# A change to a kernel

A Trainium2 kernel in raw Bass. Each change is traced through the code before it is run; then its result is given, and at the end why.

## The inputs

From the reference program:

~~~python
D_MODEL = 1024
BATCH = 1
SEQ = 1024
DEPTH = 1
CHUNK = 64
HG_HEADS = 4
HG_DK = 128
HG_DV = 128
HG_QK_W = HG_HEADS * HG_DK
HG_V_W = HG_HEADS * HG_DV
ATT_HEADS = 8
ATT_KV_HEADS = 2
ATT_GROUP = ATT_HEADS // ATT_KV_HEADS
ATT_DH = 64
ATT_Q_W = ATT_HEADS * ATT_DH
ATT_KV_W = ATT_KV_HEADS * ATT_DH
WINDOW = 128
WINDOW_CHUNKS = WINDOW // CHUNK
MIX_W = HG_V_W + ATT_Q_W
IN_WIDTHS = (HG_QK_W, HG_QK_W, HG_V_W, HG_V_W, ATT_Q_W, ATT_KV_W, ATT_KV_W)
IN_DIM = sum(IN_WIDTHS)
IN_SPLITS = tuple(sum(IN_WIDTHS[:i + 1]) for i in range(len(IN_WIDTHS) - 1))
N_BUCKETS = 32
MAX_DISTANCE = 128
N_GROUPS = 4
EXPERTS_PER_GROUP = 8
N_EXPERTS = N_GROUPS * EXPERTS_PER_GROUP
TOP_K = 2
D_EXPERT = 512
EXPERT_BLOCK = 256
ALPHA = (2.0 * DEPTH) ** 0.25
BETA = (8.0 * DEPTH) ** -0.25
EPS = 1e-5
kernel_name = "hybrid_hgrn2_swa_sink_hmoe_block"
_drawn_inputs = setup_inputs
def setup_inputs(seed: int = 0) -> dict:
    key = jax.random.key(seed)
    ks = jax.random.split(key, 24)
    L, D = DEPTH, D_MODEL
    def nrm(k, shape, scale):
        return jax.random.normal(k, shape, jnp.float32) * scale
    col_scale = jnp.concatenate([
        jnp.ones((2 * HG_QK_W,), jnp.float32), jnp.full((HG_V_W,), BETA, jnp.float32),
        jnp.ones((HG_V_W + ATT_Q_W + ATT_KV_W,), jnp.float32), jnp.full((ATT_KV_W,), BETA, jnp.float32)])
    return {
        "x": nrm(ks[0], (BATCH, SEQ, D), 1.0),
        "c": nrm(ks[1], (BATCH, D), 1.0),
        "w_in": nrm(ks[2], (L, D, IN_DIM), D ** -0.5) * col_scale,
        "b_in": nrm(ks[3], (L, IN_DIM), 0.02),
        "w_out": nrm(ks[4], (L, MIX_W, D), MIX_W ** -0.5) * BETA,
        "hg_lower": nrm(ks[5], (L + 1, HG_QK_W), 1.0),
        "hg_norm": 1.0 + nrm(ks[6], (L, HG_DV), 0.02),
        "attn_sinks": nrm(ks[7], (L, ATT_HEADS), 0.5),
        "rel_bias": nrm(ks[8], (N_BUCKETS, ATT_HEADS), 0.5),
        "ada_w": nrm(ks[9], (L, D, 6 * D), 0.5 * D ** -0.5),
        "ada_b": nrm(ks[10], (L, 6 * D), 0.02),
        "ln1_g": 1.0 + nrm(ks[11], (L, D), 0.02),
        "ln1_b": nrm(ks[12], (L, D), 0.02),
        "ln2_g": 1.0 + nrm(ks[13], (L, D), 0.02),
        "ln2_b": nrm(ks[14], (L, D), 0.02),
        "w_group": nrm(ks[15], (L, D, N_GROUPS), D ** -0.5),
        "b_group": nrm(ks[16], (L, N_GROUPS), 0.01),
        "w_sub": nrm(ks[17], (L, D, N_EXPERTS), D ** -0.5),
        "b_sub": nrm(ks[18], (L, N_EXPERTS), 0.01),
        "w1": nrm(ks[19], (L, N_EXPERTS, D, D_EXPERT), D ** -0.5),
        "w3": nrm(ks[20], (L, N_EXPERTS, D, D_EXPERT), D ** -0.5) * BETA,
        "w2": nrm(ks[21], (L, N_EXPERTS, D_EXPERT, D), D_EXPERT ** -0.5) * BETA,
    }
def setup_inputs(seed=0):
    import zlib
    import numpy as np
    out = dict(_drawn_inputs(seed))
    spreads = {}
    factors = {'b_in': 8.0,
     'hg_lower': 8.0,
     'hg_norm': 38.069,
     'attn_sinks': 64.0,
     'rel_bias': 8.0,
     'ada_b': 7.154,
     'ln1_g': 7.925,
     'ln1_b': 8.016,
     'ln2_g': 7.618,
     'ln2_b': 7.876,
     'b_group': 64.0,
     'b_sub': 64.0,
     'w_group': 5.041,
     'w_sub': 5.306,
     'w1': 4.964,
     'w3': 4.593,
     'w2': 4.613}
    for name, (base, spread) in spreads.items():
        noise = np.random.default_rng([zlib.crc32(name.encode()), seed]).standard_normal(out[name].shape)
        drawn = base * np.exp(spread * noise) if base else spread * noise
        out[name] = __import__('jax').numpy.asarray(drawn.astype(out[name].dtype))
    for name, factor in factors.items():
        out[name] = (out[name] * factor).astype(out[name].dtype)
    return out
~~~

## The kernel

This version passes the check below. Parts that the changes do not touch are left out, as marked.

~~~python
from contextlib import ExitStack
import numpy as np
import concourse.bass as bass
from concourse import mybir
P = 128
D = 1024
T = 1024
KD = D // P
NT = T // P
CHUNK = 64
HEADS = 4
HALF = 512
UNITS = HEADS * 2
LEVELS = [32, 16, 8, 4, 2, 1]
AH = 8
KVH = 2
GRP = 4
DH = 64
BAND = 192
# ... lines 20 to 23 left out
BLK = 64
NE = 32
MAX_BLOCKS = 2 * T // BLK + NE
MAX_EXPERT = T // BLK
# ... lines 28 to 30 left out
SLOT = 4096
OUTS = [((1, 1024, 1024), "float32")]
def block_kernel(nc, x, c, w_in, b_in_row, b_in_cols, w_out, hg_lower_cols, hg_norm, attn_sinks, rel_bias,
                 ada_w, ada_b, ln1_g, ln1_b, ln2_g, ln2_b, w_group, b_group, w_sub, b_sub, w1, w3, w2,
# ... lines 35 to 38 left out
    with ctx:
        def sb(name, shape, dt=f32):
            return ctx.enter_context(nc.sbuf_tensor(name, shape, dt))
        def sem(name):
            return ctx.enter_context(nc.semaphore(name))
        ring = sb("ring", [P, 6 * SLOT])
        hx = sb("hx", [P, NT * D])
        area = sb("area", [P, 17792])
        cf = sb("cf", [P, 2 * P + MAX_BLOCKS + MAX_EXPERT + NT])
# ... lines 48 to 50 left out
        keep = sb("keep", [P, HALF], mybir.dt.bfloat16)
# ... lines 52 to 55 left out
        def slot(s):
            return ring[:, s * SLOT:(s + 1) * SLOT]
        mixT = ring[:, 4 * SLOT:6 * SLOT].rearrange("p (m t) -> p m t", m=8)
        hT = hx[:, :].rearrange("p (k t) -> p k t", k=KD)
        x2 = hx[:, :].rearrange("p (t d) -> p t d", t=NT)
        ident, tri = cf[:, 0:128], cf[:, 128:256]
        iota = cf[:, 2 * P:2 * P + MAX_BLOCKS]
        thresholds = cf[:, 2 * P + MAX_BLOCKS:2 * P + MAX_BLOCKS + MAX_EXPERT]
        token_id = cf[:, 2 * P + MAX_BLOCKS + MAX_EXPERT:]
        cut = [0]
        def part(n):
            cut[0] += n
            assert cut[0] <= 17792, cut[0]
            return area[:, cut[0] - n:cut[0]]
        vtok = part(NT * 640).rearrange("p (t v) -> p t v", t=NT)
        kT = part(T)
        bias = part(AH * BAND).rearrange("p (h k) -> p h k", h=AH)
        sa_all = [part(64 + GRP * BAND) for _ in range(2)]
        ptp = part(GRP * CHUNK)
        pto = part(GRP * P)
        hg0 = cut[0]
        sg, fbuf, bcum, kbuf, score, qdec, kdec = (part(HALF) for _ in range(7))
        qbuf = [part(HALF) for _ in range(2)]
        ebuf = [part(HALF) for _ in range(2)]
        xbuf = [part(HALF) for _ in range(2)]
        state = part(8 * P).rearrange("p (c v) -> p c v", c=8)
        kdT, sq, rms = sa_all[0][:, 0:HALF], sa_all[1][:, 0:HALF], pto
        cut[0] = hg0
        xin = [part(D) for _ in range(2)] + [ring[:, 4 * SLOT + t * D:4 * SLOT + (t + 1) * D] for t in range(NT - 2)]
        xn = [part(D) for _ in range(2)]
        acc = [part(HALF) for _ in range(2)]
        adarow = part(2048)
# ... lines 88 to 91 left out
        hirow = part(HALF)
        onehot = sa_all[1][:, 0:DIFFS]
        rowbuf = pto
        cut[0] = 0
        gt1 = part(D)
        g1, b1 = part(D), part(D)
        xr = [part(D) for _ in range(2)]
        rbuf = [part(D) for _ in range(2)]
        h2T = [part(D) for _ in range(2)]
        wr = part(KD * 36).rearrange("p (k n) -> p k n", k=KD)
        br = part(36)
        lg = part(NT * 36).rearrange("p (t n) -> p t n", t=NT)
        oh = part(2 * NT * NE).rearrange("p (c t e) -> p c t e", c=2, t=NT)
        ohsum = part(NT * NE).rearrange("p (t e) -> p t e", t=NT)
        before = part(9 * NE).rearrange("p (t e) -> p t e", t=9)
        pos = part(NT * NE).rearrange("p (t e) -> p t e", t=NT)
        prod = part(2 * NT * NE)
        counted = part(NE * MAX_EXPERT).rearrange("p (e m) -> p e m", e=NE)
        blkcmp = part(MAX_BLOCKS * NE).rearrange("p (b e) -> p b e", b=MAX_BLOCKS)
        row_oh = part(2 * NT * BLK).rearrange("p (n r) -> p n r", r=BLK)
        blk_oh = part(2 * NT * MAX_BLOCKS).rearrange("p (n j) -> p n j", j=MAX_BLOCKS)
        cnt, nblk, bend, bstart, cend, shift, padding = (part(NE) for _ in range(7))
# ... lines 114 to 120 stand in the diff
        def bit(*shape):
            n = int(np.prod(shape))
            at[0] += n
            assert at[0] <= 1024
            v = small[:, at[0] - n:at[0]]
            if len(shape) == 2:
                v = v.rearrange("p (a b) -> p a b", a=shape[0])
# ... lines 128 to 160 left out
        nblki = sb("nblki", [P, NE], i32)
        bendi = sb("bendi", [P, NE], i32)
        row0i = sb("row0i", [P, MAX_BLOCKS], i32)
        slot_tok = sb("slot_tok", [P, MAX_BLOCKS + 2], i32)
        pick = sb("pick", [P, 1], i32)
        ps = ctx.enter_context(nc.psum_tensor("ps", [P, 8 * 512], f32))
        def bank(b, n=1):
            return ps[:, b * 512:(b + n) * 512]
        diffs_d = nc.dram_tensor("diffs_d", [P, AH, DIFFS], f32).ap()
        gates_d = nc.dram_tensor("gates_d", [2, D], f32).ap()
        n2_d = nc.dram_tensor("n2_d", [T, D], f32).ap()
        y_d = nc.dram_tensor("y_d", [2 * T + BLK, D], f32).ap()
        piece_in = [sem(f"piece_in{s}") for s in range(5)]
        consts_in, cols_in, rows_in, x_in = sem("consts_in"), sem("cols_in"), sem("rows_in"), [sem(f"x_in{t}") for t in range(NT)]
        set_up, filled = sem("set_up"), sem("filled")
        cond_in, cond_e, cond_ready = sem("cond_in"), sem("cond_e"), sem("cond_ready")
        xn_ready, xt_done, xt_evac = sem("xn_ready"), sem("xt_done"), sem("xt_evac")
        ada_summed, mod_done, mod_taken, mod_read, row_out = sem("ada_summed"), sem("mod_done"), sem("mod_taken"), sem("mod_read"), sem("row_out")
        lowexp = sem("lowexp")
        rel_rows, trep_done, trep_read, diffs_out, bias_in, bias_ready = (
            sem("rel_rows"), sem("trep_done"), sem("trep_read"), sem("diffs_out"), sem("bias_in"), sem("bias_ready"))
        v_done, v_evac = sem("v_done"), sem("v_evac")
        z_done, z_act, z_dve, z_sig, q_dec = (sem(n) for n in ("z_done", "z_act", "z_dve", "z_sig", "q_dec"))
        var_ready, rstd_ready, rms_ready = sem("var_ready"), sem("rstd_ready"), sem("rms_ready")
        o_scaled = sem("o_scaled")
        h_ready, xv_evac = sem("h_ready"), sem("xv_evac")
        row_ready, sa_clear = sem("row_ready"), sem("sa_clear")
        s_done, s_shift, p_exp, p_ready, pt_done, pt_evac, o_done, o_evac, sa_read = (sem(n) for n in (
            "s_done", "s_shift", "p_exp", "p_ready", "pt_done", "pt_evac", "o_done", "o_evac", "sa_read"))
        f_ready, lf_ready, scanned, e_in, e_out, x_ready, gram_done, gram_read = (sem(n) for n in (
            "f_ready", "lf_ready", "scanned", "e_in", "e_out", "x_ready", "gram_done", "gram_read"))
        dec_out, kd_in, kd_out, kd_ready, kdt_done, kdt_evac, u_done, st_ready, ho_done, sq_ready, ms_done, head_out = (
            sem(n) for n in ("dec_out", "kd_in", "kd_out", "kd_ready", "kdt_done", "kdt_evac", "u_done", "st_ready",
                             "ho_done", "sq_ready", "ms_done", "head_out"))
        mix_done, mix_read, xr_in, r_in, n2_ready, n2_out, t2_done, t2_evac, rt_done, rt_read = (
            sem("mix_done"), sem("mix_read"), [sem("xr_in0"), sem("xr_in1")], sem("r_in"), sem("n2_ready"),
# ... lines 197 to 203 stand in the diff
        hid_ready, ht_evac = [sem("hid_ready0"), sem("hid_ready1")], [sem("ht_evac0"), sem("ht_evac1")]
        silu_out, ht_done, y_done, y_scaled, y_out = (sem(n) for n in ("silu_out", "ht_done", "y_done", "y_scaled", "y_out"))
        blocks_out, ys_in = sem("blocks_out"), [sem(f"ys_in{t}") for t in range(NT)]
        fin_rows, x2_scaled = sem("fin_rows"), sem("x2_scaled")
        nmr_ready, applied, gained, fin_ready, fin_out = (sem(n) for n in ("nmr_ready", "applied", "gained", "fin_ready", "fin_out"))
        v_chain, a_chain, p_chain = sem("v_chain"), sem("a_chain"), sem("p_chain")
        held = {0: ["ada0", "kv", "wo0"], 1: ["ada1", "aq", "hq"], 2: ["ada2", "hi", "hg"],
                3: ["ada3", "ada4", "ada6", "ada8", "ada10", "hf", "wo1"], 4: ["ada5", "ada7", "ada9", "ada11"]}
        place = {n: (s, i + 1) for s, names in held.items() for i, n in enumerate(names)}
# ... lines 213 to 219 stand in the diff
        def view(name, n=512):
            return slot(place[name][0])[:, 0:KD * n].rearrange("p (k f) -> p k f", k=KD)
        def halves(buf, w):
            v = buf.rearrange("p (n two w) -> p n two w", two=2, w=w)
            return v[:, :, 0, :], v[:, :, 1, :]
        w_in_v = w_in[0].rearrange("(p k) n -> p k n", p=P)
        ada_v = ada_w[0].rearrange("(p k) n -> p k n", p=P)
        block = ctx.enter_context(nc.Block())
        @block.sync
        def _(sp):
            def load(name, src, dst):
                s, n = place[name]
                sp.dma_start(dst, src).then_inc(piece_in[s], 16)
# ... lines 233 to 236 left out
            for n in range(4):
                for t in (2 * n, 2 * n + 1):
                    sp.dma_start(xin[t], x[0, t * P:(t + 1) * P, :]).then_inc(x_in[t], 16)
                if n == 1:
                    sp.wait_ge(rows_in, 16 * 6)
                load_ada(n)
            sp.wait_ge(ada_summed, 1)
            load_z("kv", 256)
            sp.wait_ge(ada_summed, 2)
            load_z("aq")
            sp.wait_ge(ada_summed, 3)
            load_z("hi")
            sp.wait_ge(ada_summed, 4)
            load_ada(4)
            sp.wait_ge(xn_ready, NT)
            load_ada(5)
            for n in range(6, 12):
                sp.wait_ge(ada_summed, n - 1)
                load_ada(n)
            sp.wait_ge(z_done, Z0)
            load_z("hq")
            sp.wait_ge(ada_summed, 11)
            load_z("hf")
            sp.wait_ge(v_done, NT)
            load_z("hg")
            load("wo0", w_out[0, 0:512, :].rearrange("(m p) n -> p m n", p=P), slot(0).rearrange("p (m n) -> p m n", m=4))
            sp.wait_ge(z_done, Z_ALL - 2)
            wo1 = slot(3).rearrange("p (m n) -> p m n", m=4)
            for g in range(KVH):
# ... lines 266 to 275 stand in the diff
            sp.wait_ge(mix_done, NT)
# ... lines 277 to 291 stand in the diff
            nc.gpsimd.memset(keep[:], 1.0).then_inc(filled, 1)
            nc.gpsimd.memset(slot_tok[:, MAX_BLOCKS:], 0).then_inc(set_up, 1)
            nc.gpsimd.memset(eps, EPS)
            nc.gpsimd.memset(mean[:], 1.0 / P).then_inc(set_up, 1)
            pool.wait_ge(filled, 1)
            nc.gpsimd.memset(keep[:].rearrange("p (c s) -> p c s", s=CHUNK)[:, :, 0:1], 0.0).then_inc(set_up, 1)
            pool.wait_ge(set_up, 4)
# ... lines 299 to 301 left out
            skewed = bass.AP(tensor=diffs_d.tensor, offset=P - 1, ap=[[AH * DIFFS - 1, P], [DIFFS, AH], [1, BAND]])
# ... lines 303 to 306 left out
            for b in range(2):
                pool.wait_ge(n2_out[b], 16 * NT // 2)
            def gather():
                nc.gpsimd.indirect_dma_start(
                    out=xg[0:BLK, :], out_offset=None, in_=n2_d,
                    in_offset=bass.IndirectOffsetOnAxis(ap=pick[0:BLK, 0:1], axis=0)).then_inc(xg_in, 16)
            pool.wait_ge(plan_ready, 1)
            total = pool.value_load(bendi[0:1, NE - 1:NE], min_val=1, max_val=MAX_BLOCKS)
# ... lines 315 to 317 left out
            nc.gpsimd.tensor_copy(pick[0:BLK], slot_tok[0:BLK, 0:1]).then_inc(pick_ready, 1)
            pool.wait_ge(pick_ready, 1)
            gather()
            with pool.Fori(0, total) as j:
                pool.wait_ge(xg_t, j + 1)
                nc.gpsimd.tensor_copy(pick[0:BLK], slot_tok[0:BLK, bass.ds(j + 1, 1)]).then_inc(pick_ready, 1)
                pool.wait_ge(pick_ready, picks)
                pool.reg_add(picks, picks, 1)
                gather()
            pool.wait_ge(blocks_out, 1)
            for t in range(NT):
                for ch, buf in enumerate((ya, yb)):
# ... lines 330 to 335 stand in the diff
        @block.scalar
        def _(act):
            n_link = [0]
            def link(ins):
                n_link[0] += 1
                ins.then_inc(a_chain, 1)
                act.wait_ge(a_chain, n_link[0])
# ... lines 343 to 352 left out
            def sigmoid(z, col, dst, sem_out):
                act.wait_ge(z_done, z + 1)
                nc.scalar.activation(dst, bank(z % 2), ACT.Exp, bias=nbcols[:, col:col + 1], scale=-1.0).then_inc(z_act, 1)
                act.wait_ge(z_act, z + 1)
                link(nc.scalar.activation(dst, dst, ACT.Ln, bias=ones[:, 0:1]))
                nc.scalar.activation(dst, dst, ACT.Exp, scale=-1.0).then_inc(sem_out, 1)
# ... lines 359 to 363 left out
            for kind in (0, 1, 3, 4):
                act.dma_start(adac[:, kind, :], ada_b[0, kind * D:(kind + 1) * D].rearrange("(p k) -> p k", p=P)).then_inc(cols_in, 16)
# ... lines 366 to 368 left out
            act.dma_start(sink, attn_sinks.broadcast_to([P, AH])).then_inc(rows_in, 16)
            act.dma_start(hirow, b_in_row[:, 0:HALF].broadcast_to([P, HALF])).then_inc(rows_in, 16)
            act.dma_start(carry, b_in_row[:, HALF:640].broadcast_to([P, P])).then_inc(rows_in, 16)
            act.dma_start(rel_src[0:32], rel_bias).then_inc(rows_in, 16)
            for i, kind in enumerate((2, 5)):
                act.dma_start(adarow[0:1, i * D:(i + 1) * D], ada_b[0:1, kind * D:(kind + 1) * D]).then_inc(rows_in, 16)
# ... lines 375 to 391 left out
            for z in range(Z0):
                act.wait_ge(z_done, z + 1)
                half = z % 2
                dst = kT[:, half * HALF:(half + 1) * HALF] if z < 2 else mixT[:, 4 + (z - 2) // 2, half * HALF:(half + 1) * HALF]
# ... lines 396 to 399 left out
                nc.scalar.activation(dst, bank(z % 2), ACT.Identity, bias=bcols[:, col:col + 1]).then_inc(z_act, 1)
# ... lines 401 to 422 left out
            def gate_z(n):
                period, which = n // 3, n % 3
                h, half = period // 2, period % 2
                dst = (sg, qbuf[period % 2], mixT[:, h, half * HALF:(half + 1) * HALF])[which]
# ... lines 427 to 430 left out
                sigmoid(Z0 + n, (4, 0, 12)[which] + h, dst, z_sig)
# ... lines 432 to 481 left out
            for dst, src in ((gt1, gates_d[0:1, :]), (g1, ln1_g), (b1, ln1_b)):
                act.dma_start(dst, src.broadcast_to([P, D])).then_inc(r_in, 16)
# ... lines 484 to 487 left out
            act.dma_start(br[:, 0:NG], b_group.broadcast_to([P, NG])).then_inc(r_in, 16)
            act.dma_start(br[:, NG:36], b_sub.broadcast_to([P, NE])).then_inc(r_in, 16)
            for t in range(NT):
# ... lines 491 to 494 left out
                act.dma_start(n2_d[t * P:(t + 1) * P, :], rbuf[t % 2]).then_inc(n2_out[t % 2], 16)
# ... lines 496 to 498 left out
                if t >= 2:
                    act.wait_ge(rt_done, t - 1)
                for k in range(KD):
                    last = nc.scalar.activation(h2T[t % 2][:, k * P:(k + 1) * P], bank(4, 2)[:, k * P:(k + 1) * P],
                                                ACT.Identity, bias=modc[:, 3, k:k + 1], scale=modc[:, 4, k:k + 1])
                last.then_inc(t2_evac, 1)
            act.wait_ge(rexp_in, 1)
# ... lines 506 to 517 stand in the diff
                for k in range(KD):
                    last = nc.scalar.activation(xT[:, k * BLK:(k + 1) * BLK], bank(0)[:, k * BLK:(k + 1) * BLK],
                                                ACT.Identity, bias=modc[:, 3, k:k + 1], scale=modc[:, 4, k:k + 1])
                last.then_inc(xT_evac, 1)
            nc.scalar.preload_act_table(ACT.Silu)
            evac_block(1)
            act.wait_ge(rows_ready, 1)
            total = act.value_load(bendi[0:1, NE - 1:NE], min_val=1, max_val=MAX_BLOCKS)
            with act.Fori(0, total) as j:
                row = act.value_load(row0i[0:1, bass.ds(j, 1)], min_val=0, max_val=2 * T)
                for half in range(2):
                    f = slice(half * 2 * P, (half + 1) * 2 * P)
                    act.wait_ge(gu_done[half], j + 1)
                    nc.scalar.activation(sl[BLK:P, f], bank(2 + half)[0:BLK, 0:2 * P], ACT.Silu).then_inc(silu_out, 1)
                evac_block(j + 2)
                act.wait_ge(y_scaled, j + 2)
# ... lines 534 to 539 stand in the diff
                    root(t % 2)
                if t:
                    act.wait_ge(nmr_ready, t)
                    nc.scalar.activation(ya[t - 1], ya[t - 1], ACT.Identity, bias=nmr[:, (t - 1) % 2, :],
                                         scale=rstd[:, (t - 1) % 2, :]).then_inc(applied, 1)
            for t in range(NT):
                act.wait_ge(fin_ready, t + 1)
                act.dma_start(out[0, t * P:(t + 1) * P, :], ya[t]).then_inc(fin_out, 16)
            act.wait_ge(fin_out, 16 * NT)
        @block.vector
        def _(dve):
# ... lines 551 to 557 left out
            def normalise(src, dst, s, done=None):
                V.bn_stats(stats[:, s, 0:6], src[:, 0:512])
                link(V.bn_stats(stats[:, s, 6:12], src[:, 512:1024]))
# ... lines 561 to 564 left out
                ins = V.tensor_scalar(dst, src, mv[:, s, 0:1], rstd[:, s, :], ALU.subtract, ALU.mult)
# ... lines 566 to 600 left out
            def lower_bounds():
                dve.wait_ge(cols_in, 16 * 7)
                link(V.tensor_tensor(lowd, lowc[:, 0, :], lowc[:, 1, :], ALU.max))
                V.tensor_tensor(lowc, lowc, lowd[:, None, :].broadcast_to([P, 2, HEADS]), ALU.subtract).then_inc(lowexp, 1)
# ... lines 605 to 610 left out
            def take_mod(n):
# ... lines 612 to 616 left out
                link(V.tensor_tensor(acc[half].rearrange("p (g k) -> p g k", k=KD),
                                     bank(2 + half).rearrange("p (g k) -> p g k", k=KD),
                                     ident[:, half * 64:(half + 1) * 64, None].broadcast_to([P, 64, KD]), ALU.mult))
# ... lines 620 to 627 left out
            V.tensor_copy(cond_wide, cond[:, :, None].broadcast_to([P, KD, P])).then_inc(cond_ready, 1)
# ... lines 629 to 636 left out
            V.tensor_copy(relb[0:32, :].rearrange("b (h m) -> b h m", h=AH),
                          rel_src[0:32, :, None].broadcast_to([32, AH, P])).then_inc(rel_rows, 1)
# ... lines 639 to 672 left out
            def attn_shift(n):
# ... lines 674 to 676 left out
                src = bank(2, 2).rearrange("p (h k) -> p h k", h=GRP)[:, :, lo:BAND]
# ... lines 678 to 680 left out
                V.scalar_tensor_tensor(v, src, DH ** -0.5, bias[:, g * GRP:(g + 1) * GRP, lo:], ALU.mult, ALU.add).then_inc(sa_read, 1)
# ... lines 682 to 684 left out
                V.tensor_tensor(v, v, mx[:, n % 2, :, None].broadcast_to([P, GRP, BAND - lo]), ALU.subtract)
                V.tensor_tensor(esink[:, n % 2, :], sink[:, g * GRP:(g + 1) * GRP], mx[:, n % 2, :], ALU.subtract).then_inc(s_shift, 1)
            def attn_divide(n):
# ... lines 688 to 694 left out
                V.tensor_tensor(v, v, rden[:, n % 2, :, None].broadcast_to([P, GRP, BAND - lo]), ALU.mult).then_inc(p_ready, 1)
            def level_exponent(u, lv):
# ... lines 697 to 699 left out
                ref = lo[:, :, w - 1:w].broadcast_to([P, HALF // (2 * w), w])
# ... lines 701 to 704 left out
            def level_factors(u, lv):
                w = LEVELS[lv]
                klo, _ = halves(kbuf, w)
                _, qhi = halves(qbuf[u % 2], w)
# ... lines 709 to 715 left out
            def take_gram(u, s):
# ... lines 717 to 719 left out
                if s == 0:
                    if u:
                        dve.wait_ge(ho_done, u)
                    V.tensor_tensor(sc, g.rearrange("p (i t) -> p i t", i=4), ident[:, None, :].broadcast_to([P, 4, P]), ALU.mult).then_inc(gram_read, 1)
                else:
                    dve.wait_ge(gram_read, 7 * u + s)
                    w = LEVELS[s - 1]
                    V.copy_predicated(sc.rearrange("p i (n two w) -> p i n two w", two=2, w=w)[:, :, :, 1, :],
                                      masks[:, s * P:(s + 1) * P].rearrange("p (n two w) -> p n two w", two=2, w=w)[:, None, :, 1, :]
                                      .broadcast_to([P, 4, P // 2 // w, w]),
                                      g[:, 0:2 * P].rearrange("p (i n w) -> p i n w", i=4, w=w)).then_inc(gram_read, 1)
            def gate_z(n):
                z, ph, phalf = Z0 + n, n // 6, (n // 3) % 2
                dst = qbuf[phalf] if n % 3 == 1 else mixT[:, ph, phalf * HALF:(phalf + 1) * HALF]
                col = (0 if n % 3 == 1 else 12) + ph
                dve.wait_ge(z_sig, n + 1)
                V.scalar_tensor_tensor(dst, bank(z % 2), bcols[:, col:col + 1], dst, ALU.add, ALU.mult).then_inc(z_dve, 1)
# ... lines 737 to 746 left out
            def head_norm(u):
                dve.wait_ge(rms_ready, u + 1)
                dve.wait_ge(z_dve, 2 * u + 2)
                g = mixT[:, u // 2, (u % 2) * HALF:(u % 2 + 1) * HALF]
# ... lines 751 to 766 left out
            for period in range(UNITS + 1):
                u = period - 1
                h = u // 2
                for part3 in range(3):
# ... lines 771 to 775 left out
                    if part3 == 0:
# ... lines 777 to 784 left out
                        V.tensor_tensor(kdec.rearrange("p (c s) -> p c s", s=CHUNK),
                                        b3[:, :, CHUNK - 1:CHUNK].broadcast_to([P, 8, CHUNK]), b3, ALU.subtract).then_inc(kd_in, 1)
# ... lines 787 to 820 left out
            def take_logits(t):
# ... lines 822 to 829 left out
                pt = prod[:, 0:NE].rearrange("p (e g) -> p e g", g=NG)
                link(V.tensor_tensor(pt, lg[:, t, NG:36].rearrange("p (g e) -> p e g", g=NG),
                                     oh4[:, t, None, :].broadcast_to([P, EPG, NG]), ALU.mult))
# ... lines 833 to 838 left out
            for t in range(NT):
                dve.wait_ge(mix_done, t + 1)
                dve.wait_ge(xr_in[t % 2], 16 * (t // 2 + 1))
                if t >= 2:
                    dve.wait_ge(n2_out[t % 2], 16 * (t // 2))
# ... lines 844 to 856 left out
            V.tensor_tensor(gexp, lg[:, :, 0:NG], gmax[:, :, 0:1].broadcast_to([P, NT, NG]), ALU.subtract).then_inc(rexp_in, 1)
            V.tensor_tensor(ex, emax[:, :, 1], emax[:, :, 0], ALU.subtract).then_inc(rexp_in, 1)
            for ch in range(2):
                link(V.tensor_copy(eidx[:, ch, :], eix[:, :, ch]))
                link(V.scalar_tensor_tensor(eid[:, ch, :], gsel, float(EPG), eidx[:, ch, :], ALU.mult, ALU.add))
                link(V.tensor_tensor(oh[:, ch], iota[:, None, 0:NE].broadcast_to([P, NT, NE]),
                                     eid[:, ch, :, None].broadcast_to([P, NT, NE]), ALU.is_equal))
# ... lines 864 to 870 left out
            link(V.tensor_copy(cnt, bank(1)[:, 0:NE]))
            link(V.tensor_tensor(counted, cnt[:, :, None].broadcast_to([P, NE, MAX_EXPERT]),
                                 thresholds[:, None, :].broadcast_to([P, NE, MAX_EXPERT]), ALU.is_gt))
            link(V.tensor_reduce(nblk, counted, AX.X, ALU.add))
            link(V.tensor_scalar(nblk, nblk, 1.0, None, ALU.max))
            link(V.tensor_tensor_scan(bend, ones[:, 0:NE], nblk, 0.0, ALU.mult, ALU.add))
            link(V.tensor_tensor_scan(cend, ones[:, 0:NE], cnt, 0.0, ALU.mult, ALU.add))
            link(V.tensor_tensor(bstart, bend, nblk, ALU.subtract))
            link(V.tensor_tensor(cend, cend, cnt, ALU.subtract))
            link(V.scalar_tensor_tensor(shift, bstart, float(BLK), cend, ALU.mult, ALU.subtract))
            link(V.tensor_tensor(pos, bank(0)[:, 0:NT * NE].rearrange("p (t e) -> p t e", t=NT),
                                 cend[:, None, :].broadcast_to([P, NT, NE]), ALU.add))
# ... lines 883 to 888 left out
            for ch in range(2):
                ins = V.tensor_tensor(pv[:, ch], oh[:, ch], shift[:, None, :].broadcast_to([P, NT, NE]), ALU.mult)
# ... lines 891 to 894 left out
            link(V.tensor_scalar(bitsi[:], sloti[:], BLK - 1, None, ALU.bitwise_and))
            link(V.tensor_copy(rowf, bitsi[:]))
            link(V.tensor_tensor(slotf, slotf, rowf, ALU.subtract))
            link(V.tensor_scalar(blkf, slotf, 1.0 / BLK, None, ALU.mult))
            flat = (lambda v: v.rearrange("p c t -> p (c t)"))
            V.tensor_tensor(row_oh, iota[:, None, 0:BLK].broadcast_to([P, 2 * NT, BLK]),
                            flat(rowf)[:, :, None].broadcast_to([P, 2 * NT, BLK]), ALU.is_equal)
            link(V.tensor_tensor(blk_oh, iota[:, None, :].broadcast_to([P, 2 * NT, MAX_BLOCKS]),
                                 flat(blkf)[:, :, None].broadcast_to([P, 2 * NT, MAX_BLOCKS]), ALU.is_equal))
            for ch in range(2):
                half = blk_oh[:, ch * NT:(ch + 1) * NT, :]
                ins = V.tensor_tensor(half, half, token_id[:, :, None].broadcast_to([P, NT, MAX_BLOCKS]), ALU.mult)
            ins.then_inc(slots_ready, 1)
            V.tensor_copy(nblki[0:1], nblk[0:1])
            V.tensor_copy(bendi[0:1], bend[0:1]).then_inc(plan_ready, 1)
            dve.wait_ge(table_done, 1)
            V.tensor_copy(slot_tok[0:BLK, 0:MAX_BLOCKS], bank(2)[0:BLK, 0:MAX_BLOCKS]).then_inc(table_ready, 1)
            link(V.scalar_tensor_tensor(padding[0:1], nblk[0:1], float(BLK), cnt[0:1], ALU.mult, ALU.subtract))
            link(V.tensor_tensor(blkcmp[0:1], iota[0:1, :, None].broadcast_to([1, MAX_BLOCKS, NE]),
                                 bend[0:1, None, :].broadcast_to([1, MAX_BLOCKS, NE]), ALU.is_ge))
            link(V.tensor_tensor(blkcmp[0:1], blkcmp[0:1], padding[0:1, None, :].broadcast_to([1, MAX_BLOCKS, NE]), ALU.mult))
            link(V.tensor_reduce(row0f[0:1], blkcmp[0:1], AX.X, ALU.add))
            link(V.scalar_tensor_tensor(row0f[0:1], iota[0:1], float(BLK), row0f[0:1], ALU.mult, ALU.subtract))
            V.tensor_copy(row0i[0:1], row0f[0:1]).then_inc(rows_ready, 1)
            dve.wait_ge(rexp_out, 2)
            link(V.tensor_reduce(psel, gexp, AX.X, ALU.add))
            link(V.tensor_scalar(den, ex, 1.0, None, ALU.add))
# ... lines 922 to 928 stand in the diff
            with dve.Fori(0, total) as j:
                for half in range(2):
                    f = slice(half * 2 * P, (half + 1) * 2 * P)
                    dve.wait_ge(silu_out, j * 2 + 1 + half)
                    V.tensor_tensor(hid[BLK:P, f], sl[BLK:P, f], bank(2 + half)[BLK:P, 0:2 * P], ALU.mult).then_inc(hid_ready[half], 1)
                for half in range(2):
                    dve.wait_ge(ht_done, j * 2 + 1 + half)
                    V.tensor_copy(hidT[:, half * P:(half + 1) * P], bank(4 + half)[:, 0:P]).then_inc(ht_evac[half], 1)
                dve.wait_ge(y_done, j + 1)
                dve.wait_ge(y_out, j * 32 + 16)
                V.tensor_tensor(yo, bank(6), gt2, ALU.mult).then_inc(y_scaled, 1)
            dve.wait_ge(y_out, total * 32 + 16)
            dve.wait_ge(xg_in, total * 16 + 16)
            V.memset(stats[:, 0, 0:1], 0.0).then_inc(blocks_out, 1)
            dve.wait_ge(x2_scaled, NT)
            dve.wait_ge(blocks_out, 1)
# ... lines 945 to 959 left out
            def gain(t):
                dve.wait_ge(applied, t + 1)
                V.tensor_tensor(ya[t], ya[t], g2, ALU.mult).then_inc(gained, 1)
# ... lines 963 to 971 left out
        def _(pe):
            M = nc.tensor.matmul
            def transposes(src, dst, n, step):
                v = src.rearrange("p (d k) -> p k d", k=step)
                for k in range(n):
                    last = nc.tensor.transpose(dst[:, k * P:(k + 1) * P], v[:, k, :], ident)
# ... lines 978 to 984 left out
            def reduce_mod(n):
                pe.wait_ge(ada_summed, n + 1)
                kind, half = n // 2, n % 2
                if kind in (2, 5):
# ... lines 989 to 991 left out
                    M(bank(3), lhsT=ones[:], rhs=acc[n % 2], start=True, stop=False)
                    last = M(bank(3), lhsT=ones[0:1, :], rhs=adarow[0:1, r * 512:(r + 1) * 512], start=False, stop=True)
                else:
                    v = acc[n % 2].rearrange("p (m k) -> p k m", k=KD)
                    for k in range(KD):
                        last = M(bank(2)[half * 64:half * 64 + 64, kind * KD + k:kind * KD + k + 1],
                                 lhsT=v[:, k, :], rhs=ones[:, 0:1], start=True, stop=True)
                last.then_inc(mod_done, 1)
            def product_mod(n):
# ... lines 1001 to 1005 left out
                for k in range(KD):
                    last = M(bank(2 + n % 2), lhsT=cond_wide[:, k, :], rhs=view(f"ada{n}")[:, k, :], start=(k == 0), stop=(k == KD - 1))
                last.then_inc(mod_done, 1)
            def bias_row(h):
                if h >= 2:
                    pe.wait_ge(trep_read, h - 1)
                M(bank(h % 2)[:, 0:DIFFS], lhsT=relb[0:32, h * P:(h + 1) * P], rhs=onehot[0:32, :], start=True, stop=True).then_inc(trep_done, 1)
# ... lines 1013 to 1033 left out
            def z_steps(z, stationary, half, ks):
                for k in ks:
                    last = M(bank(z % 2), lhsT=stationary[:, k], rhs=hT[:, k, half * HALF:(half + 1) * HALF],
# ... lines 1037 to 1052 left out
            def attn_scores(n):
# ... lines 1054 to 1058 left out
                for j in range(GRP):
                    last = M(bank(2, 2)[:, j * 256 + lo:j * 256 + BAND],
# ... lines 1061 to 1063 left out
            def attn_transpose(n):
# ... lines 1065 to 1069 left out
                for j in range(GRP):
                    last = nc.tensor.transpose(bank(4)[:, j * P:(j + 1) * P], p[:, 128 + j * BAND:256 + j * BAND], ident)
                if i:
                    for j in range(GRP):
                        last = nc.tensor.transpose(bank(5)[:, j * CHUNK:(j + 1) * CHUNK], p[0:CHUNK, j * BAND:j * BAND + P],
                                                   ident[0:CHUNK, 0:CHUNK])
                last.then_inc(pt_done, 1)
            def attn_values(n):
# ... lines 1078 to 1082 left out
                last = M(o, lhsT=vtok[:, i, 512 + base:512 + base + DH], rhs=pto, start=True, stop=(i == 0))
                if i:
                    last = M(o.rearrange("p (j t) -> p j t", j=GRP)[:, :, 0:CHUNK],
# ... lines 1086 to 1088 left out
            def gram(u, s):
# ... lines 1090 to 1100 left out
                for i in range(4):
                    rhs = b[:, i * P:(i + 1) * P]
                    if s:
                        _, rhs = halves(rhs, LEVELS[s - 1])
                    last = M(bank(4 + s % 2)[:, i * n:(i + 1) * n], lhsT=a[:, i * P:(i + 1) * P], rhs=rhs,
                             start=True, stop=True)
                last.then_inc(gram_done, 1)
            def decayed_keys(u):
# ... lines 1109 to 1111 left out
                for i in range(4):
                    last = nc.tensor.transpose(bank(2)[:, i * P:(i + 1) * P], kdec[:, i * P:(i + 1) * P], ident)
                last.then_inc(kdt_done, 1)
            def state_updates(u):
                h, half = u // 2, u % 2
                pe.wait_ge(kdt_evac, u + 1)
                for cc in range(8):
                    i, r = cc // 2, (cc % 2) * CHUNK
                    last = M(bank(2 + cc % 2)[:, i * P:(i + 1) * P], lhsT=kdT[r:r + CHUNK, i * P:(i + 1) * P],
                             rhs=vtok[r:r + CHUNK, half * 4 + i, h * P:(h + 1) * P], start=True, stop=True)
                last.then_inc(u_done, 1)
            def head_product(u):
# ... lines 1124 to 1129 left out
                for i in range(4):
                    o = bank(6)[:, i * P:(i + 1) * P]
                    M(o, lhsT=vtok[:, half * 4 + i, h * P:(h + 1) * P], rhs=score[:, i * P:(i + 1) * P], start=True, stop=False,
                      skip_group_check=True)
                    for cc in (2 * i, 2 * i + 1):
                        last = M(bank(6)[:, cc * CHUNK:(cc + 1) * CHUNK], lhsT=state[:, cc, :], rhs=qdec[:, cc * CHUNK:(cc + 1) * CHUNK],
                                 start=False, stop=True, skip_group_check=True)
                last.then_inc(ho_done, 1)
            def mean_square(u):
# ... lines 1139 to 1141 left out
                M(bank(7), lhsT=mean[:], rhs=sq, start=True, stop=True).then_inc(ms_done, 1)
            arrived(pe, "hi")
            for i in range(NT):
                for step in range(2):
# ... lines 1146 to 1151 left out
                    for k in range(4 * step, 4 * step + 4):
                        M(bank(i % 2), lhsT=hT[:, k, i * P:(i + 1) * P], rhs=view("hi")[:, k, :], start=(k == 0), stop=(k == KD - 1))
                    if step:
                        for k in range(KD):
                            last = M(bank(6 + i % 2)[:, 0:P], lhsT=hT[:, k, i * P:(i + 1) * P], rhs=view("kv", 256)[:, k, P:2 * P],
# ... lines 1157 to 1198 left out
            wo = [slot(s).rearrange("p (m n) -> p m n", m=4) for s in (0, 3)]
# ... lines 1200 to 1204 left out
            def route(t):
# ... lines 1206 to 1209 left out
                for k in range(KD):
                    last = M(bank(6 + t % 2)[:, 0:36], lhsT=h2T[t % 2][:, k * P:(k + 1) * P], rhs=wr[:, k, :],
                             start=(k == 0), stop=(k == KD - 1))
                last.then_inc(rt_done, 1)
            for t in range(NT):
                if t >= 2:
                    pe.wait_ge(mix_read, t - 1)
                for half in range(2):
                    for m in range(8):
                        last = M(bank(2 * (t % 2) + half), lhsT=mixT[:, m, t * P:(t + 1) * P],
                                 rhs=wo[m // 4][:, m % 4, half * HALF:(half + 1) * HALF], start=(m == 0), stop=(m == 7))
# ... lines 1221 to 1229 left out
            M(bank(0)[:, 0:NT * NE], lhsT=tri, rhs=ohsum, start=True, stop=False)
            M(bank(0)[:, 0:NT * NE], lhsT=ones[:], rhs=before[:, 0:NT, :], start=False, stop=True)
            M(bank(1)[:, 0:NE], lhsT=ones[:], rhs=before[:, NT, :], start=True, stop=True).then_inc(ranked, 1)
            pe.wait_ge(slots_ready, 1)
            for n in range(2 * NT):
                last = M(bank(2)[0:BLK, 0:MAX_BLOCKS], lhsT=row_oh[:, n, :], rhs=blk_oh[:, n, :], start=(n == 0), stop=(n == 2 * NT - 1))
            last.then_inc(table_done, 1)
            pe.wait_ge(plan_ready, 1)
            blocks = pe.alloc_register("blocks")
            arrivals = pe.alloc_register("arrivals")
            gated = [pe.alloc_register(f"gated{half}") for half in range(2)]
            for counter in (blocks, *gated):
                pe.reg_mov(counter, 1)
            pe.reg_mov(arrivals, 32)
            def transpose_tokens():
                v = xg[0:BLK, :].rearrange("p (d k) -> p k d", k=KD)
                for k in range(KD):
                    last = nc.tensor.transpose(bank(0)[:, k * BLK:(k + 1) * BLK], v[:, k, :], ident[0:BLK, 0:BLK])
# ... lines 1248 to 1290 stand in the diff
    f[:, :P] = np.eye(P)
    f[:, P:2 * P] = i[:, None] < i[None, :]
    f[:, 2 * P:2 * P + MAX_BLOCKS] = np.arange(MAX_BLOCKS)
    f[:, 2 * P + MAX_BLOCKS:2 * P + MAX_BLOCKS + MAX_EXPERT] = np.arange(MAX_EXPERT) * BLK
    f[:, 2 * P + MAX_BLOCKS + MAX_EXPERT:] = np.arange(NT)[None, :] * P + i[:, None]
    m = np.zeros((P, 7, P), np.int32)
    for n, w in enumerate(LEVELS):
# ... lines 1298 to 1306 left out
def kernel(**inputs):
# ... lines 1308 to 1314 left out
    order = np.arange(w_in.shape[2])
# ... lines 1316 to 1322 left out
    for k in ("hg_norm", "attn_sinks", "rel_bias", "ada_w", "ada_b", "ln1_g", "ln1_b", "ln2_g", "ln2_b", "w_group",
              "b_group", "w_sub", "b_sub", "w1", "w3", "w2"):
# ... lines 1325 to 1335 left out
~~~

## The check

Each version is built for the chip and then run in the instruction-level simulator with its race detector on. The run must end, and the outputs must be finite and agree with the reference within bounds. A version can fail by a data race, a semaphore race, a deadlock, NaN or inf, wrong values, a read of memory that it has not written, or a refusal by the build. The simulator fills memory that was never written with NaN and refuses most reads of bytes that still belong to an earlier tile.

## Change 1, to the kernel above

~~~diff
--- before.py
+++ after.py
@@ -114,7 +114,9 @@
         row0f = part(MAX_BLOCKS)
         cut[0] = 0
         xg, xT, sl, hid, hidT, yo, gt2 = part(D), part(HALF), part(DE), part(DE), part(2 * P), part(HALF), part(HALF)
-        g2, b2 = part(D), part(D)
+        g2 = part(D)
+        b2 = xg
+        late = [part(SLOT) for _ in range(3)]
         ya = [ring[:, t * D:(t + 1) * D] for t in range(NT)]
         yb = [ring[:, (NT + t) * D:(NT + t + 1) * D] for t in range(NT)]
         at = [0]
@@ -197,7 +199,7 @@
             [sem("n2_out0"), sem("n2_out1")], sem("t2_done"), sem("t2_evac"), sem("rt_done"), sem("rt_read"))
         rexp_in, rexp_out, onehots, ranked, slots_ready, table_done, table_ready, plan_ready, rows_ready = (sem(n) for n in (
             "rexp_in", "rexp_out", "onehots", "ranked", "slots_ready", "table_done", "table_ready", "plan_ready", "rows_ready"))
-        w1_in, w3_in, w2_in = ([sem(f"{n}_in{b}") for b in range(2)] for n in ("w1", "w3", "w2"))
+        w1_in, w3_in, w2_in = ([sem(f"{n}_in{b}") for b in range(3)] for n in ("w1", "w3", "w2"))
         pick_ready = sem("pick_ready")
         xg_in, xg_t, xT_evac = sem("xg_in"), sem("xg_t"), sem("xT_evac")
         gu_done = [sem("gu_done0"), sem("gu_done1")]
@@ -213,7 +215,8 @@
         W_COL = {"hq": 0, "hf": 512, "hi": 1024, "hg": 1536, "aq": 2048, "kv": 2560}
         Z0 = 10
         Z_ALL = Z0 + 3 * UNITS
-        W1, W3, W2 = (1, 3), (2, 4), (0, 5)
+        SETS = 3
+        W1, W3, W2 = [slot(1), slot(3), late[0]], [slot(2), slot(4), late[1]], [slot(0), slot(5), late[2]]
         def arrived(eng, name):
             s, n = place[name]
             eng.wait_ge(piece_in[s], 16 * n)
@@ -266,10 +269,10 @@
                 rows = w_out[0, 512 + g * 256:768 + g * 256, :].rearrange("(j p) n -> p j n", p=DH)
                 sp.dma_start(wo1[g * DH:(g + 1) * DH, :, :], rows).then_inc(piece_in[3], 16)
             def load_gate_up(b, e):
-                sp.dma_start(slot(W1[b]), w1[0][e].rearrange("o (p k) f -> (o p) (k f)", p=P)).then_inc(w1_in[b], 16)
-                sp.dma_start(slot(W3[b]), w3[0][e].rearrange("o (p k) f -> (o p) (k f)", p=P)).then_inc(w3_in[b], 16)
+                sp.dma_start(W1[b], w1[0][e].rearrange("o (p k) f -> (o p) (k f)", p=P)).then_inc(w1_in[b], 16)
+                sp.dma_start(W3[b], w3[0][e].rearrange("o (p k) f -> (o p) (k f)", p=P)).then_inc(w3_in[b], 16)
             def load_down(b, e):
-                sp.dma_start(slot(W2[b]).rearrange("p (k f) -> p k f", k=4),
+                sp.dma_start(W2[b].rearrange("p (k f) -> p k f", k=4),
                              w2[0][e].rearrange("o (k p) f -> (o p) k f", p=P)).then_inc(w2_in[b], 16)
             sp.wait_ge(z_done, Z_ALL)
             load_gate_up(0, slice(0, 1))
@@ -277,15 +280,22 @@
             load_down(0, slice(0, 1))
             load_gate_up(1, slice(1, 2))
             load_down(1, slice(1, 2))
-            sp.wait_ge(plan_ready, 1)
-            with sp.Fori(1, NE // 2) as i:
-                for b in range(2):
-                    e = i * 2 + b
-                    last = sp.value_load(bendi[0:1, bass.ds(e - 2, 1)], min_val=1, max_val=MAX_BLOCKS)
-                    sp.wait_ge(gu_done[1], last)
-                    load_gate_up(b, bass.ds(e, 1))
-                    sp.wait_ge(y_done, last)
-                    load_down(b, bass.ds(e, 1))
+            sp.wait_ge(rows_ready, 1)
+            for b in range(2):
+                sp.wait_ge(n2_out[b], 16 * NT // 2)
+            load_gate_up(2, slice(2, 3))
+            load_down(2, slice(2, 3))
+            def load_expert(b, e):
+                last = sp.value_load(bendi[0:1, bass.ds(e - SETS, 1)], min_val=1, max_val=MAX_BLOCKS)
+                sp.wait_ge(gu_done[1], last)
+                load_gate_up(b, bass.ds(e, 1))
+                sp.wait_ge(y_done, last)
+                load_down(b, bass.ds(e, 1))
+            with sp.Fori(1, NE // SETS) as i:
+                for b in range(SETS):
+                    load_expert(b, i * SETS + b)
+            for e in range(NE // SETS * SETS, NE):
+                load_expert(e % SETS, e)
         @block.gpsimd
         def _(pool):
             nc.gpsimd.memset(ones[:], 1.0).then_inc(set_up, 1)
@@ -330,6 +340,7 @@
                     nc.gpsimd.indirect_dma_start(
                         out=buf[t], out_offset=None, in_=y_d,
                         in_offset=bass.IndirectOffsetOnAxis(ap=yrowi[:, ch, t:t + 1], axis=0)).then_inc(ys_in[t], 16)
+            pool.wait_ge(fin_rows, 16 * 4)
             for t in range(NT):
                 pool.wait_ge(gained, t + 1)
                 nc.gpsimd.tensor_tensor(ya[t], ya[t], b2, ALU.add).then_inc(fin_ready, 1)
@@ -506,12 +517,11 @@
             nc.scalar.activation(gexp, gexp, ACT.Exp).then_inc(rexp_out, 1)
             act.wait_ge(rexp_in, 2)
             nc.scalar.activation(ex, ex, ACT.Exp).then_inc(rexp_out, 1)
-            for dst, src in ((g2, ln2_g), (b2, ln2_b)):
-                act.dma_start(dst, src.broadcast_to([P, D])).then_inc(fin_rows, 16)
+            act.dma_start(g2, ln2_g.broadcast_to([P, D])).then_inc(fin_rows, 16)
             for half in range(2):
                 act.dma_start(gt2[half * BLK:(half + 1) * BLK, :],
                               gates_d[1:2, half * HALF:(half + 1) * HALF].broadcast_to([BLK, HALF])).then_inc(fin_rows, 16)
-            act.wait_ge(fin_rows, 16 * 4)
+            act.wait_ge(fin_rows, 16 * 3)
             act.dma_start(y_d[2 * T:2 * T + BLK, :].rearrange("r (h c) -> (r h) c", h=2), gt2).then_inc(y_out, 16)
             def evac_block(count):
                 act.wait_ge(xg_t, count)
@@ -534,6 +544,8 @@
                 for half in range(2):
                     act.dma_start(y_d[bass.ds(row, BLK), half * HALF:(half + 1) * HALF],
                                   yo[half * BLK:(half + 1) * BLK, :]).then_inc(y_out, 16)
+            act.wait_ge(blocks_out, 1)
+            act.dma_start(b2, ln2_b.broadcast_to([P, D])).then_inc(fin_rows, 16)
             nc.scalar.preload_act_table_set("natural_log_exp_and_others")
             for t in range(NT + 1):
                 if t < NT:
@@ -922,7 +934,7 @@
             link(V.tensor_tensor(den, den, psel, ALU.mult))
             link(V.reciprocal(wa, den))
             link(V.tensor_tensor(wb, wa, ex, ALU.mult))
-            dve.wait_ge(fin_rows, 16 * 4)
+            dve.wait_ge(fin_rows, 16 * 3)
             dve.wait_ge(plan_ready, 1)
             total = dve.value_load(bendi[0:1, NE - 1:NE], min_val=1, max_val=MAX_BLOCKS)
             dve.sem_inc(y_scaled, 1)
@@ -1248,43 +1260,47 @@
                 last.then_inc(xg_t, 1)
             pe.wait_ge(xg_in, 16)
             transpose_tokens()
-            with pe.Fori(0, NE // 2) as i:
-                for b in range(2):
-                    w1v, w3v = (slot(s[b]).rearrange("p (k f) -> p k f", k=KD) for s in (W1, W3))
-                    w2v = slot(W2[b]).rearrange("p (k f) -> p k f", k=4)
-                    own = pe.value_load(nblki[0:1, bass.ds(i * 2 + b, 1)], min_val=1, max_val=MAX_EXPERT)
-                    with pe.Fori(0, own):
-                        pe.wait_ge(w1_in[b], i * 16 + 16)
-                        pe.wait_ge(w3_in[b], i * 16 + 16)
-                        pe.wait_ge(xT_evac, blocks)
+            def expert(i, b):
+                w1v, w3v = (s[b].rearrange("p (k f) -> p k f", k=KD) for s in (W1, W3))
+                w2v = W2[b].rearrange("p (k f) -> p k f", k=4)
+                own = pe.value_load(nblki[0:1, bass.ds(i * SETS + b, 1)], min_val=1, max_val=MAX_EXPERT)
+                with pe.Fori(0, own):
+                    pe.wait_ge(w1_in[b], i * 16 + 16)
+                    pe.wait_ge(w3_in[b], i * 16 + 16)
+                    pe.wait_ge(xT_evac, blocks)
+                    for half in range(2):
+                        if half:
+                            pe.wait_ge(xg_in, arrivals)
+                            pe.reg_add(arrivals, arrivals, 16)
+                            transpose_tokens()
+                        f = slice(half * 2 * P, (half + 1) * 2 * P)
+                        for k in range(KD):
+                            x_k = xT[:, k * BLK:(k + 1) * BLK]
+                            M(bank(2 + half)[0:BLK, 0:2 * P], lhsT=x_k, rhs=w1v[:, k, f], start=(k == 0), stop=(k == KD - 1))
+                            last = M(bank(2 + half)[BLK:P, 0:2 * P], lhsT=x_k, rhs=w3v[:, k, f], start=(k == 0), stop=(k == KD - 1))
+                        last.then_inc(gu_done[half], 1)
+                    for half in range(2):
+                        pe.wait_ge(hid_ready[half], gated[half])
+                        pe.reg_add(gated[half], gated[half], 1)
+                        for k in (2 * half, 2 * half + 1):
+                            last = nc.tensor.transpose(bank(4 + half)[:, (k % 2) * BLK:(k % 2 + 1) * BLK],
+                                                       hid[BLK:P, k * P:(k + 1) * P], ident[BLK:P, BLK:P])
+                        last.then_inc(ht_done, 1)
+                    pe.wait_ge(w2_in[b], i * 16 + 16)
+                    pe.wait_ge(y_scaled, blocks)
+                    for k in range(4):
+                        if k % 2 == 0:
+                            pe.wait_ge(ht_evac[k // 2], blocks)
                         for half in range(2):
-                            if half:
-                                pe.wait_ge(xg_in, arrivals)
-                                pe.reg_add(arrivals, arrivals, 16)
-                                transpose_tokens()
-                            f = slice(half * 2 * P, (half + 1) * 2 * P)
-                            for k in range(KD):
-                                x_k = xT[:, k * BLK:(k + 1) * BLK]
-                                M(bank(2 + half)[0:BLK, 0:2 * P], lhsT=x_k, rhs=w1v[:, k, f], start=(k == 0), stop=(k == KD - 1))
-                                last = M(bank(2 + half)[BLK:P, 0:2 * P], lhsT=x_k, rhs=w3v[:, k, f], start=(k == 0), stop=(k == KD - 1))
-                            last.then_inc(gu_done[half], 1)
-                        for half in range(2):
-                            pe.wait_ge(hid_ready[half], gated[half])
-                            pe.reg_add(gated[half], gated[half], 1)
-                            for k in (2 * half, 2 * half + 1):
-                                last = nc.tensor.transpose(bank(4 + half)[:, (k % 2) * BLK:(k % 2 + 1) * BLK],
-                                                           hid[BLK:P, k * P:(k + 1) * P], ident[BLK:P, BLK:P])
-                            last.then_inc(ht_done, 1)
-                        pe.wait_ge(w2_in[b], i * 16 + 16)
-                        pe.wait_ge(y_scaled, blocks)
-                        for k in range(4):
-                            if k % 2 == 0:
-                                pe.wait_ge(ht_evac[k // 2], blocks)
-                            for half in range(2):
-                                last = M(bank(6)[half * BLK:(half + 1) * BLK, :], lhsT=hidT[:, k * BLK:(k + 1) * BLK],
-                                         rhs=w2v[:, k, half * HALF:(half + 1) * HALF], start=(k == 0), stop=(k == 3))
-                        last.then_inc(y_done, 1)
-                        pe.reg_add(blocks, blocks, 1)
+                            last = M(bank(6)[half * BLK:(half + 1) * BLK, :], lhsT=hidT[:, k * BLK:(k + 1) * BLK],
+                                     rhs=w2v[:, k, half * HALF:(half + 1) * HALF], start=(k == 0), stop=(k == 3))
+                    last.then_inc(y_done, 1)
+                    pe.reg_add(blocks, blocks, 1)
+            with pe.Fori(0, NE // SETS) as i:
+                for b in range(SETS):
+                    expert(i, b)
+            for b in range(NE % SETS):
+                expert(NE // SETS, b)
 def constants():
     i = np.arange(P)
     f = np.zeros((P, 2 * P + MAX_BLOCKS + MAX_EXPERT + NT), np.float32)
~~~

### Trace

1. The hunks, in order.
- Area layout: `g2` stays, `b2` becomes an alias of `xg`, and `late` takes three SLOT-wide pieces.
- `w1_in`, `w3_in`, `w2_in` go from 2 to 3 semaphores each.
- `SETS = 3`; `W1`, `W3`, `W2` become lists of access patterns instead of slot numbers.
- SP: the load helpers index those lists. The wait on `plan_ready` becomes waits on `rows_ready` and `n2_out`, then set 2 is loaded. The expert loop runs in threes with a static tail.
- Pool: a new wait for `fin_rows` at 64 before `b2` is added.
- ACT: the `b2` load leaves the early group, whose wait drops to 48, and is issued after `blocks_out`.
- DVE: its `fin_rows` wait drops to 48.
- PE: the expert body becomes a function, run ten times three and then twice.

2. Space. The last layout holds `xg` 1024, `xT` 512, `sl` 512, `hid` 512, `hidT` 256, `yo` 512 and `gt2` 512, which is 3840 floats (DE is taken as D_EXPERT, 512). `g2` ends at 4864. `late` adds 12288 and ends at 17152, against the asserted 17792. That leaves 640 floats, 2560 bytes. `area` itself does not grow, so the SBUF total is unchanged. The `late` pieces are 4864:8960, 8960:13056 and 13056:17152.

3. Which older tiles lie under `late`? With MAX_BLOCKS 64 and MAX_EXPERT 16, the routing layout places `xr` at 3072:5120, `rbuf` at 5120:7168, `h2T` at 7168:9216, `wr` through `prod` at 9216:11652, `counted` to 12164, `blkcmp` to 14212, `row_oh` to 15236, `blk_oh` to 16260, the seven small rows to 16484 and `row0f` to 16548. Every one of them except part of `xr` falls under the new weights, so the new load has many earlier readers to wait for.

4. Does SP wait for all of them? The lines are `sp.wait_ge(rows_ready, 1)` and `sp.wait_ge(n2_out[b], 16 * NT // 2)` for both b.
- `rows_ready` comes from `V.tensor_copy(row0i[0:1], row0f[0:1])`, the last printed reader of `row0f`. `padding` and `blkcmp` are read earlier in the linked chain.
- PE reads `row_oh` and `blk_oh` in the table matmuls, which end in `table_done`; DVE waits for that before `slot_tok`, hence before `rows_ready`.
- PE reads `ohsum` and `before` in the matmuls ending in `ranked`; DVE then consumes their banks. That wait line is left out, but `cnt` is copied out of bank 1.
- `h2T` and `wr` are read by `route`, ending in `rt_done`; the logits consumed by DVE come from it.
- `rbuf` is the source of ACT's stores to `n2_d`. DVE does not cover the last two stores, but n2_out at 64 in each of two semaphores covers four DMAs of 16 each.

5. Could DVE still use that region after `rows_ready`? The next lines touch `psel`, `gexp`, `ex`, `den`, `wa`, `wb`. None appears in the printed `part` list, so none lies under `late` there; their declarations are among the omitted lines. The expert loop uses `hid`, `sl`, `hidT`, `yo`, `gt2`, all below 3840. The final phase uses `ya`, `yb` in the ring and `g2` at 3840:4864. No conflict appears.

6. `bendi` on SP was guarded by `plan_ready`. `rows_ready` is incremented by a later DVE instruction, and the Trainium skill's PSUM page says the VectorE queue is strict FIFO. Several linked instructions also complete between the `bendi` copy and `row0i`. The read is covered.

7. Expert loop on SP. Sets 0, 1, 2 receive experts 0, 1, 2 statically. `Fori(1, 10)`: i=1 gives experts 3, 4, 5; i=5 gives 15, 16, 17; i=9 gives 27, 28, 29. The tail is `range(30, 32)`, with e % 3 equal to 0 and 1. Expert 3 waits for `bendi[0]`, the block count through expert 0, the previous owner of set 0; expert 31 waits for `bendi[28]`, and 28 % 3 is 1, the same set. `gu_done[1]` covers W1 and W3, since half 1 is the last to read them; `y_done` covers W2.

8. PE: i=0 waits for 16, i=9 for 160, and the tail `expert(10, b)` for 176, the eleventh load of set 0 or 1. Set 0 holds 0, 3, ..., 30, eleven loads; set 2 holds 2, ..., 29, ten loads. `nblki` index i*3+b reaches 29 and then 30, 31. The register counters `blocks`, `arrivals` and `gated` live outside the function and continue. Two loads never share a semaphore in flight, because the later one follows PE's wait for the earlier.

9. Is there a cycle? Set 2 waits only for routing results and the `n2_out` stores, none of which needs the expert loop. SP has no earlier duty held behind `rows_ready` that routing needs: its preceding lines are weight loads. Expert e's load needs only expert e−3 finished. No cycle closes.

10. `b2 = xg`. PE's last transpose of `xg` is within the last block's half 1, before its `y_done`. DVE waits for y_done, then `y_out` at total*32+16, then `xg_in` at total*16+16, which includes the extra prefetched gather. Then it increments `blocks_out`. ACT waits for that before writing `b2`, so both the reads and the gather writes precede it. ACT has already issued all of its `y_out` DMAs, so DVE's wait can finish.

11. `fin_rows`: three early DMAs make 48. Could the late DMA satisfy DVE's 48? It is issued only after `blocks_out`, which follows that DVE wait in program order, so 48 means `g2` and both `gt2` pieces. Pool's 64 requires all four in full, and comes before its first read of `b2`. Pool issues the `ys_in` gathers first, so nothing upstream is held.

12. Operands: the new weights are [128, 4096] SBUF slices with unit step, the same shape as a ring slot, legal for DMA and for matmul moving operands. Each rearrange (8 by 512, 4 by 1024) divides 4096. Three extra semaphores come out of the 256 on the core, of which some are reserved. `bass.ds` with plain integers, and the added loop registers, are not settled by the printed lines, but nothing there forbids them.

13. Forecast: no fault is found. The riskiest new access is the set 2 load over the routing tiles, closed by `sp.wait_ge(rows_ready, 1)` with the `n2_out` waits; the alias of `b2` is closed by `act.wait_ge(blocks_out, 1)` and Pool's wait for 64. The remaining doubt is an unseen reader in omitted lines. A pass is expected.

Verdict before the run: it passes the check (chance of passing: 86 in 100).

### Result

The version passed the check.

## Why change 1 passed

A near version failed with a data race:

~~~text
RaceCondition: Single-core race (core 0)
WRITE(area) without proper synchronization with prior op READ(area) that updates n2_out0 to 64, but this WRITE only waited on n2_out0 >= 48. Both are SDMA packets (numbered per (queue, engine) ring, over the whole run, in the order their producers registered them): prior is packets on HWDGE queue of Activation (qActDynamicHW) engines 0,1,2,3,4,5,6,7,8,9,10,11,12,13,14,15 (#38 on engine 0); current is packets on HWDGE queue of SP (qSPDynamicHW) engines 0,1,2,3,4,5,6,7,8,9,10,11,12,13,14,15 (#35 on engine 0): different DMA queues, and nothing but a waited semaphore orders packets across queues.  [cut]
[cut]
~~~

From that version to this one:

~~~diff
--- before.py
+++ after.py
@@ -282,4 +282,6 @@
             load_down(1, slice(1, 2))
             sp.wait_ge(rows_ready, 1)
+            for b in range(2):
+                sp.wait_ge(n2_out[b], 16 * NT // 2)
             load_gate_up(2, slice(2, 3))
             load_down(2, slice(2, 3))
~~~

The riskiest access is the early load of set 2. `late[0]` spans `area` 4864:8960 and covers both `rbuf` tiles, 5120:7168. ACT stores `rbuf[t % 2]` to `n2_d` and increments `n2_out[t % 2]`, 16 per DMA, four DMAs per semaphore, so each ends at 64. DVE waits for `16 * (t // 2)` before reusing a tile, at most 48, so the stores of t=6 and t=7 are proved by nothing that leads to `rows_ready`. The added `sp.wait_ge(n2_out[b], 16 * NT // 2)` asks for 64 on both semaphores.

The near version differs only in lacking that loop. Its message is this case: the prior read of `area` "updates n2_out0 to 64", the write "only waited on n2_out0 >= 48". The store is in ACT's queue, the weight load in SP's. The reader is the t=6 store from `rbuf[0]`; the write is likely the w1 load into `late[0]`, since the message gives no tile names.

The rule, from the message, is that across queues only a waited semaphore orders packets. The DMA page agrees that, for two DMAs on different queues like these, the ordering a kernel author has is the completion semaphore. `b2 = xg` is kept right by `act.wait_ge(blocks_out, 1)`, and Pool's wait for 64.

On a chip. No chip run of this version is shown, and a pass in the simulator leaves that open.

The trace in hindsight. The forecast was right. Step 4 decided it: it separated `rows_ready` from the last two stores and counted 64 on each `n2_out`, which the near run's message confirms for `n2_out0`. The layout, 17152 of 17792, the expert indices and the semaphore values 16, 160 and 176 recount correctly. Step 4 does not name the readers of `xr`, whose last 256 floats (4864:5120) lie under `late[0]`; the lines that read `xr` are left out. Steps 4 and 5 also rested on left-out lines (DVE's wait on `ranked`, the declarations of `psel` and others). The pass settles step 12's doubt about `bass.ds` with plain integers and the loop registers for the build and the simulator, and the unseen readers of step 13 for the simulator only.

To carry over. To overwrite, from another queue, tiles that an earlier DMA store still reads, compare the highest value of that store's semaphore that the new write has waited for, itself or through the waits that lead to it, with its final value: a reuse wait inside the loop does not by itself prove the last store of each buffer, and a later compute semaphore does not supply it unless its engine already knew that store complete.
